# Neighbourhood-attention scores: two query blocks per PSUM bank, computed in one call

A Trainium2 kernel in raw Bass, reviewed for correctness before it was run.

## The reference

~~~python
import jax, jax.numpy as jnp
from jax import lax
import numpy as np
D_MODEL = 1024
BATCH = 1
SEQ = 512
DEPTH = 2
HEAD_DIM = 64
GRID_W = 64
NA_HEADS = 4
NA_WIN_ROWS = 8
NA_WIN_COLS = 16
DIL_HEADS = 6
DIL_PATTERNS = ((128, 1), (512, 4), (2048, 16))
DIL_Q_BLOCK = 128
CONV_CH = 384
CONV_WIDTH = 31
ROPE_THETA = 10000.0
NORM_EPS = 1e-6
NEG_INF = -1e30
NA_W = NA_HEADS * HEAD_DIM
DIL_W = DIL_HEADS * HEAD_DIM
D_MIX = NA_W + DIL_W + CONV_CH
D_IN = 4 * NA_W + 4 * DIL_W + 3 * CONV_CH
kernel_name = "hybrid_na_dilated_conformer_block"
def rms_norm(x, g):
    xf = x.astype(jnp.float32)
    y = xf * lax.rsqrt(jnp.mean(xf * xf, axis=-1, keepdims=True) + NORM_EPS)
    return (y * g.astype(jnp.float32)).astype(x.dtype)
def rotary(x, pos):
    half = HEAD_DIM // 2
    inv_freq = jnp.power(ROPE_THETA, -jnp.arange(half, dtype=jnp.float32) * 2.0 / HEAD_DIM)
    ang = pos.astype(jnp.float32)[:, None] * inv_freq[None, :]
    cos = jnp.cos(ang)[None, :, None, :]
    sin = jnp.sin(ang)[None, :, None, :]
    xf = x.astype(jnp.float32)
    x1, x2 = xf[..., :half], xf[..., half:]
    return jnp.concatenate([x1 * cos - x2 * sin, x2 * cos + x1 * sin], axis=-1).astype(x.dtype)
def neighbourhood_attention(q, k, v, rpb):
    B, S, H, dh = q.shape
    rows = S // GRID_W
    kh = min(NA_WIN_ROWS, rows)
    kw = NA_WIN_COLS
    def to_grid(t):
        return t.reshape(B, rows, GRID_W, H, dh).transpose(1, 0, 3, 2, 4)
    qg, kg, vg = to_grid(q), to_grid(k), to_grid(v)
    cols = np.arange(GRID_W)
    col_start = np.clip(cols - kw // 2, 0, GRID_W - kw)
    col_idx = col_start[:, None] + np.arange(kw)[None, :]
    col_off = col_idx - cols[:, None] + (NA_WIN_COLS - 1)
    bias_cols = rpb[:, :, col_off]
    scale = HEAD_DIM ** -0.5
    def row_step(args):
        q_row, r = args
        r0 = jnp.clip(r - kh // 2, 0, rows - kh)
        k_rows = lax.dynamic_slice_in_dim(kg, r0, kh, axis=0)
        v_rows = lax.dynamic_slice_in_dim(vg, r0, kh, axis=0)
        k_win = k_rows[:, :, :, col_idx]
        v_win = v_rows[:, :, :, col_idx]
        row_off = r0 + jnp.arange(kh) - r + (NA_WIN_ROWS - 1)
        bias = bias_cols[:, row_off].transpose(0, 2, 1, 3)
        s = jnp.einsum('bhcd,ibhcjd->bhcij', q_row, k_win).astype(jnp.float32) * scale
        s = s + bias[None].astype(jnp.float32)
        p = jax.nn.softmax(s.reshape(B, H, GRID_W, kh * kw), axis=-1)
        p = p.reshape(B, H, GRID_W, kh, kw).astype(v.dtype)
        return jnp.einsum('bhcij,ibhcjd->bhcd', p, v_win)
    out = lax.map(row_step, (qg, jnp.arange(rows)))
    return out.transpose(1, 0, 3, 2, 4).reshape(B, S, H * dh)
def dilated_attention(q, k, v):
    B, S, H, dh = q.shape
    nblk = S // DIL_Q_BLOCK
    kt = k.transpose(0, 2, 1, 3)
    vt = v.transpose(0, 2, 1, 3)
    qb = q.transpose(0, 2, 1, 3).reshape(B, H, nblk, DIL_Q_BLOCK, dh).transpose(2, 0, 1, 3, 4)
    offsets = [d * np.arange(-((w // 2) // d), (w // 2) // d + 1) for (w, d) in DIL_PATTERNS]
    scale = HEAD_DIM ** -0.5
    def block_step(args):
        q_blk, start = args
        pos = start + jnp.arange(DIL_Q_BLOCK)
        outs, lses = [], []
        for off in offsets:
            idx = pos[:, None] + off[None, :]
            valid = (idx >= 0) & (idx < S)
            idx_c = jnp.clip(idx, 0, S - 1)
            k_sel = jnp.take(kt, idx_c, axis=2)
            v_sel = jnp.take(vt, idx_c, axis=2)
            s = jnp.einsum('bhqd,bhqnd->bhqn', q_blk, k_sel).astype(jnp.float32) * scale
            s = jnp.where(valid, s, NEG_INF)
            lse = jax.nn.logsumexp(s, axis=-1, keepdims=True)
            p = jnp.exp(s - lse).astype(v.dtype)
            outs.append(jnp.einsum('bhqn,bhqnd->bhqd', p, v_sel).astype(jnp.float32))
            lses.append(lse)
        wts = jax.nn.softmax(jnp.stack(lses, axis=0), axis=0)
        return jnp.sum(wts * jnp.stack(outs, axis=0), axis=0).astype(q.dtype)
    out = lax.map(block_step, (qb, jnp.arange(nblk) * DIL_Q_BLOCK))
    return out.transpose(1, 0, 3, 2, 4).reshape(B, S, H * dh)
def conformer_conv(a, b, w_dw, b_dw, ln_g, ln_b, w_pw, b_pw):
    u = a * jax.nn.sigmoid(b)
    y = lax.conv_general_dilated(
        u, w_dw[:, None, :].astype(u.dtype), window_strides=(1,),
        padding=[(CONV_WIDTH // 2, CONV_WIDTH // 2)],
        dimension_numbers=('NWC', 'WIO', 'NWC'), feature_group_count=CONV_CH) + b_dw
    yf = y.astype(jnp.float32)
    mu = jnp.mean(yf, axis=-1, keepdims=True)
    var = jnp.mean(jnp.square(yf - mu), axis=-1, keepdims=True)
    yn = ((yf - mu) * lax.rsqrt(var + NORM_EPS) * ln_g.astype(jnp.float32) + ln_b.astype(jnp.float32)).astype(u.dtype)
    return jax.nn.silu(yn) @ w_pw + b_pw
def hybrid_layer(x, g, w_in, rpb, w_dw, b_dw, ln_g, ln_b, w_pw, b_pw, w_out, pos):
    B, S, _ = x.shape
    h = rms_norm(x, g)
    z = h @ w_in
    splits = [int(s) for s in np.cumsum([NA_W] * 4 + [DIL_W] * 4 + [CONV_CH] * 2)]
    aq, ak, av, ag, bq, bk, bv, bg, ca, cb, cg = jnp.split(z, splits, axis=-1)
    def heads(t, n):
        return t.reshape(B, S, n, HEAD_DIM)
    ya = neighbourhood_attention(heads(aq, NA_HEADS), heads(ak, NA_HEADS), heads(av, NA_HEADS), rpb)
    ya = ya * jax.nn.silu(ag)
    yb = dilated_attention(rotary(heads(bq, DIL_HEADS), pos), rotary(heads(bk, DIL_HEADS), pos),
                           heads(bv, DIL_HEADS))
    yb = yb * jax.nn.silu(bg)
    yc = conformer_conv(ca, cb, w_dw, b_dw, ln_g, ln_b, w_pw, b_pw) * jax.nn.silu(cg)
    return x + jnp.concatenate([ya, yb, yc], axis=-1) @ w_out
def setup_inputs(seed: int = 0) -> dict:
    key = jax.random.key(seed)
    ks = jax.random.split(key, 13)
    f32 = jnp.float32
    x = jax.random.normal(ks[0], (BATCH, SEQ, D_MODEL), f32)
    norm_g = 1.0 + 0.01 * jax.random.normal(ks[1], (DEPTH, D_MODEL), f32)
    w_in = jax.random.normal(ks[2], (DEPTH, D_MODEL, D_IN), f32) * D_MODEL ** -0.5
    na_rpb = 0.02 * jax.random.normal(ks[3], (DEPTH, NA_HEADS, 2 * NA_WIN_ROWS - 1, 2 * NA_WIN_COLS - 1), f32)
    conv_w = jax.random.normal(ks[4], (DEPTH, CONV_WIDTH, CONV_CH), f32) * CONV_WIDTH ** -0.5
    conv_b = 0.01 * jax.random.normal(ks[5], (DEPTH, CONV_CH), f32)
    conv_ln_g = 1.0 + 0.01 * jax.random.normal(ks[6], (DEPTH, CONV_CH), f32)
    conv_ln_b = 0.01 * jax.random.normal(ks[7], (DEPTH, CONV_CH), f32)
    pw_w = jax.random.normal(ks[8], (DEPTH, CONV_CH, CONV_CH), f32) * CONV_CH ** -0.5
    pw_b = 0.01 * jax.random.normal(ks[9], (DEPTH, CONV_CH), f32)
    w_out = jax.random.normal(ks[10], (DEPTH, D_MIX, D_MODEL), f32) * D_MIX ** -0.5
    final_g = 1.0 + 0.01 * jax.random.normal(ks[11], (D_MODEL,), f32)
    return {"x": x, "norm_g": norm_g, "w_in": w_in, "na_rpb": na_rpb, "conv_w": conv_w,
            "conv_b": conv_b, "conv_ln_g": conv_ln_g, "conv_ln_b": conv_ln_b, "pw_w": pw_w,
            "pw_b": pw_b, "w_out": w_out, "final_g": final_g}
def reference(x, norm_g, w_in, na_rpb, conv_w, conv_b, conv_ln_g, conv_ln_b, pw_w, pw_b, w_out, final_g):
    pos = jnp.arange(x.shape[1])
    h = x
    for l in range(DEPTH):
        h = hybrid_layer(h, norm_g[l], w_in[l], na_rpb[l], conv_w[l], conv_b[l], conv_ln_g[l],
                         conv_ln_b[l], pw_w[l], pw_b[l], w_out[l], pos)
    return rms_norm(h, final_g)
_drawn_inputs = setup_inputs
def setup_inputs(seed=0):
    import zlib
    import numpy as np
    out = dict(_drawn_inputs(seed))
    spreads = {}
    factors = {'norm_g': 8.0,
     'na_rpb': 8.0,
     'conv_b': 8.0,
     'conv_ln_g': 8.0,
     'conv_ln_b': 8.0,
     'pw_b': 8.0,
     'final_g': 5.652}
    for name, (base, spread) in spreads.items():
        noise = np.random.default_rng([zlib.crc32(name.encode()), seed]).standard_normal(out[name].shape)
        drawn = base * np.exp(spread * noise) if base else spread * noise
        out[name] = __import__('jax').numpy.asarray(drawn.astype(out[name].dtype))
    for name, factor in factors.items():
        out[name] = (out[name] * factor).astype(out[name].dtype)
    return out
~~~

## The kernel before

This version passed the check below.

Parts that the change does not touch are left out, as marked.

~~~python
from contextlib import ExitStack
import numpy as np
import concourse.bass as bass
from concourse import mybir
F32 = mybir.dt.float32
F32R = mybir.dt.float32r
ALU = mybir.AluOpType
ACT = mybir.ActivationFunctionType
P = 128
SEQ = 512
D = 1024
DEPTH = 2
GRID_W = 64
ROWS = SEQ // GRID_W
HD = 64
NA_HEADS, DIL_HEADS = 4, 6
WIN_COLS = 16
PATTERNS = ((128, 1), (512, 4), (2048, 16))
CONV_CH = 384
TAPS = 31
HALO = TAPS // 2
EPS = 1e-6
NEG = -1e30
KD = D // P
CT = CONV_CH // P
QT = SEQ // P
IN_TILES = [("cb", 0), ("bq", 0), ("ca", 0), ("bk", 0), ("cb", 1), ("ca", 1), ("bq", 1), ("cb", 2), ("bk", 1),
# ... lines 28 to 32 left out
PART_AT = {"aq": 0, "ak": 256, "av": 512, "ag": 768, "bq": 1024, "bk": 1408, "bv": 1792, "bg": 2176,
           "ca": 2560, "cb": 2944, "cg": 3328}
N_IN = len(IN_TILES)
PRE = 9
N_CH = N_IN + CT + KD
FIRST = 4
SPL = 5
AHEAD = SPL - 2
CAST_AHEAD = SPL - 1
assert N_CH % SPL == 0
PAIRS = 5
DPAIRS = DIL_HEADS // 2
UPP = 8
UNITS = PAIRS * UPP
LAG = 2
PROBS = LAG + 2
SLOTS = UNITS + LAG + 1
DUNITS = DPAIRS * UPP
Y_OF_PAIR = [2, 3, 4, 0, 1]
K_ORDER = [2, 3, 4, 0, 5, 6, 1, 7]
NAW = 32
NA_LO = [0, 8, 24, 32]
NKEY = ROWS * NAW
NEG_TILE = 896
PREP = 8 + CT * TAPS + 4 * CT
P_G, P_W, P_B = 0, 8, 8 + CT * TAPS
P_LG, P_LB, P_PB = P_B + CT, P_B + 2 * CT, P_B + 3 * CT
# ... lines 60 to 62 left out
WARM = 13
COL_HALF, BC_HALF = 2, 3
X_LATE = 6
Y_BEFORE_W = 6
LN_SUM, LN_MEAN, LN_COL, LN_BC, LN_SILU = 23, 24, 27, 30, 31
# ... lines 68 to 77 left out
def build(nc, xT, w_in, w_pw, w_out, prm, gfin, nabias, lncnt, rope, out):
    with ExitStack() as ctx:
        def sb(name, shape, dt=F32):
            return ctx.enter_context(nc.sbuf_tensor(name, shape, dt))
        def bank(name):
            return ctx.enter_context(nc.psum_tensor(name, [P, SEQ], F32))
        def sem(name):
            return ctx.enter_context(nc.semaphore(name))
# ... lines 86 to 90 left out
        w_lo = sb("w_lo", [P, SPL, KD, P], F32R)
        q_hi = sb("q_hi", [P, 2, SEQ], F32R)
        q_lo = sb("q_lo", [P, 2, SEQ], F32R)
        k_hi = sb("k_hi", [P, 2, SEQ], F32R)
        k_lo = sb("k_lo", [P, 2, SEQ], F32R)
        v = sb("v", [P, 2, 2 * QT, P])
        vT = sb("vT", [P, SEQ])
# ... lines 98 to 102 left out
        th = sb("th", [P, SEQ])
        prob = sb("prob", [P, PROBS, SEQ])
        pT = sb("pT", [P, 2, QT, SEQ])
        raw = pT[:, :, :, :].rearrange("p r a (b t) -> p (r a b) t", t=P).rearrange("p (r k) t -> p r k t", r=FIRST)
        bias = sb("bias", [P, 2, NKEY])
        sq = sb("sq", [P, 2, SEQ])
        zs, zsw = sq[:, 0, :], sq[:, 1, :]
# ... lines 110 to 126 left out
        acc = [bank("acc0"), bank("acc1")]
        sc = [bank("sc0"), bank("sc1")]
        tp = [bank("tp0"), bank("tp1")]
        ob = bank("ob")
# ... lines 131 to 168 left out
        klo_ready = sem("klo_ready")
        s_ready = sem("s_ready")
        m_ready = sem("m_ready")
        e_ready = sem("e_ready")
# ... lines 173 to 189 left out
        MISC_COL, MISC_BC = 0, 1
        MISC_V = {0: [2], 1: [3], 2: [4], 3: [6, 8], 4: [10, 11]}
        MISC_MEAN, MISC_LCOL, MISC_LBC = 5, 7, 9
        MISC_L = 12
        V_AT = {5: (0, 0), 13: (1, 0), 17: (2, 0), 25: (3, 0), 28: (3, 1), 34: (4, 0), 36: (4, 1)}
        ROPES = 2 * DPAIRS
        ADD_L = (KD - 1) + 2 * (CT - 1)
        LN_ADDS = KD - 1 + CT - 1
        SQ_L = KD + CT
        STEPS = CT * (TAPS + 1)
        ACC0 = N_CH + 2
        def chunk_src(l, c):
            if c < N_IN:
                return w_in[l, c], KD
            if c < N_IN + CT:
                return w_pw[l, c - N_IN], CT
            return w_out[l, c - N_IN - CT], KD
        def landed(l, c):
            done = N_CH * l + c
            return 16 * (done // SPL + 1 - (done % SPL < FIRST))
        def rows_of(c):
            return CT if N_IN <= c < N_IN + CT else KD
        def follows(l, c):
            l, c = (l, c) if c < N_CH else (l + 1, c - N_CH)
            return (l, c) if l < DEPTH else None
        def gate_at(c):
            return 2 * (c - PRE) + 2
        TH_SEQ = [key for _, _, key in sorted(
            [(LN_SILU + 2 * j, 0, ("ln", j)) for j in range(CT)] +
            [(gate_at(c), 1, t) for c, t in enumerate(IN_TILES) if t[0][1] == "g"])]
        TH_L = len(TH_SEQ)
        Y_OF_GATE = {"ag": 0, "bg": 2, "cg": 5}
        def emptied(l, c):
            return ACC0 + N_CH * l + c + 1
        def x_tile(l, k):
            return emptied(l - 1, N_IN + CT + k)
        def bank_of(c):
            return sc[0] if c == 2 else acc[c % 2]
        def v_tile(g):
            return IN_TILES.index(("bv", g) if g < DPAIRS else ("av", g - DPAIRS))
        def rope_of(c):
            kind, j = IN_TILES[c]
            return 2 * j + (kind == "bk") if kind in ("bq", "bk") else None
        def qk_of(c):
            kind, j = IN_TILES[c]
            return (j + (kind[0] == "a") * DPAIRS, kind[1] == "k") if kind[1] in "qk" else None
        HI_AT = {2 * (IN_TILES.index(t) - PRE) + (4 if t[0][0] == "b" else 2): qk_of(IN_TILES.index(t))
                 for t in IN_TILES if t[0][1] in "qk"}
        def tile_at(n):
            return PRE + n // 2, n % 2 == 1
        FINAL = [(sc[0], 0, 0), (sc[1], 1, 0), (tp[0], 2, 0), (tp[1], 3, 0),
                 (ob, 0, 1), (acc[0], 1, 1), (acc[1], 2, 1), (misc, 3, 1)]
        res = pT[:, :, :, :].rearrange("p h k t -> p (h k) t")
        block = ctx.enter_context(nc.Block())
        @block.sync
        def _(sp):
            def load(c):
                sp.dma_start(raw[:, c, :, :], w_in[0, c]).then_inc(raw_in[c], 16)
            def load_first(i):
                part = slice(*W0_PARTS[i])
                sp.dma_start(raw[:, 0, part, :], w_in[0, 0][:, part, :]).then_inc(w0_in[i // 2], 16)
            def swap(l, r):
                sp.wait_ge(acc_free, emptied(l, IN_TILES.index(("bk" if r % 2 else "bq", r // 2))))
                for h in range(4):
                    o = 32 * (h ^ 1)
                    sp.dma_start(zsw[32 * h:32 * h + 32, :], zs[o:o + 32, :]).then_inc(swap_in, 16)
            def load_bias(l, un):
                b = un - DUNITS
                sp.wait_ge(m_ready, UNITS * l + (un - 1 if b >= 2 else DUNITS - 4))
                sp.dma_start(bias[:, b % 2, :], nabias[l, b]).then_inc(bias_in[b % 2], 16)
            sp.dma_start(par[:, :], prm[0]).then_inc(par_in, 16)
            for i, k in enumerate(K_ORDER):
                if i in W0_PARTS:
                    load_first(i)
# ... lines 264 to 271 left out
            for l in range(DEPTH):
# ... lines 273 to 275 left out
                for n in range(UNITS):
                    c, ends = tile_at(n)
                    if ends and (r := rope_of(c)) is not None:
                        swap(l, r)
                    if n == DUNITS - 4:
                        load_bias(l, DUNITS)
                        load_bias(l, DUNITS + 1)
                    if DUNITS <= n < UNITS - 2:
                        load_bias(l, n + 2)
                if l + 1 < DEPTH:
# ... lines 286 to 291 left out
            sp.wait_ge(out_in, 16 * QT)
        @block.tensor
        def _(pe):
            def products(c, a_hi, a_lo, first=0, end=None, order=None, ready=None, used=None):
                slot, to, K = c % SPL, bank_of(c), rows_of(c)
                end = K if end is None else end
                for i in range(first, end):
                    k = i if order is None else order[i]
                    if ready is not None:
                        pe.wait_ge(ready[0], ready[1] + i + 1)
                    nc.tensor.matmul(to[:, :], w_hi[:, slot, k, :], a_hi[:, k, :], start=i == 0, stop=False)
                    nc.tensor.matmul(to[:, :], w_lo[:, slot, k, :], a_hi[:, k, :], start=False, stop=False)
                    last = nc.tensor.matmul(to[:, :], w_hi[:, slot, k, :], a_lo[:, k, :], start=False, stop=i == K - 1)
                    if i == K - 1:
                        last.then_inc(tile_done, 1)
                    elif used is not None:
                        last.then_inc(used, 1)
            def open_tile(l, c):
                if N_CH * l + c < FIRST:
                    pe.wait_ge(lo_ready, c)
                else:
                    pe.wait_ge(wlo_in[(N_CH * l + c) % SPL], landed(l, c))
                if c == 2:
                    if l:
                        pe.wait_ge(m_ready, UNITS * l)
                else:
                    pe.wait_ge(acc_free, emptied(l, c - 2))
            def in_tile(l, c, first=0, end=KD, ready=None):
                if first == 0 and (l, c) != (0, 0):
                    open_tile(l, c)
                products(c, act_hi, act_lo, first, end, order=K_ORDER, ready=ready)
            def take_misc(l, k):
                pe.wait_ge(misc_free, MISC_L * l + k)
            def norm_col(l, k, adds):
                take_misc(l, k)
                pe.wait_ge(add_done, adds)
                for a in range(QT):
                    last = nc.tensor.matmul(misc[:, a * P:a * P + 1], ssq[:, a * P:(a + 1) * P], ones[:, 0:1],
                                            start=True, stop=True)
                last.then_inc(misc_ready, 1)
            def norm_bc(l, k, diags):
                take_misc(l, k)
                pe.wait_ge(diag_ready, diags)
                nc.tensor.matmul(misc[:, :], ones[:, :], acc2[:, :], start=True, stop=True).then_inc(misc_ready, 1)
            def scores(l, n):
                g, _, b = unit(n)
                if n % UPP == 0:
                    pe.wait_ge(qlo_ready, PAIRS * l + g + 1)
                    pe.wait_ge(klo_ready, PAIRS * l + g + 1)
                if n:
                    pe.wait_ge(m_ready, UNITS * l + n)
                first, w = (0, SEQ) if g < DPAIRS else (ROWS * NA_LO[b], NKEY)
                for i, (q, k) in enumerate(((q_hi, k_hi), (q_lo, k_hi), (q_hi, k_lo))):
                    for h in range(2):
                        own = slice(HD * h, HD * (h + 1))
                        last = nc.tensor.matmul(sc[h][:, 0:w], q[own, g % 2, b * P:(b + 1) * P],
                                                k[own, g % 2, first:first + w], start=i == 0, stop=i == 2)
                        if i == 2:
                            last.then_inc(s_ready, 1)
            def turn(l, n):
                g, h, b = unit(n)
                pe.wait_ge(p_ready, UNITS * l + n + 1)
                if n >= 2:
                    pe.wait_ge(pt_ready, UNITS * l + n - 1)
                blocks = QT if g < DPAIRS else NKEY // P
                for k in range(blocks):
                    last = nc.tensor.transpose(tp[n % 2][:, k * P:(k + 1) * P],
                                               prob[:, n % PROBS, k * P:(k + 1) * P], ident[:, :])
                last.then_inc(t_ready, 1)
            def turn_v(l, g, rnd):
                pe.wait_ge(acc_free, emptied(l, v_tile(g)))
                take_misc(l, MISC_V[g][rnd])
                for i in range(QT):
                    if g < DPAIRS:
                        src = vT[:, i * P:(i + 1) * P]
                    else:
                        b, half = divmod(rnd * QT + i, 2)
                        first = ROWS * NA_LO[b] + half * P
                        src = vT[:, first:first + P]
                    last = nc.tensor.transpose(misc[:, i * P:(i + 1) * P], src, ident[:, :])
                last.then_inc(misc_ready, 1)
            def values(l, g):
                pe.wait_ge(pt_ready, UNITS * l + UPP * (g + 1))
                pe.wait_ge(misc_free, MISC_L * l + MISC_V[g][-1] + 1)
                if g >= 1:
                    pe.wait_ge(pair_final, PAIRS * l + g)
                if g < DPAIRS:
                    for k in range(QT):
                        for h in range(2):
                            last = nc.tensor.matmul(ob[HD * h:HD * (h + 1), :], v[:, g % 2, k, HD * h:HD * (h + 1)],
                                                    pT[:, h, k, :], start=k == 0, stop=k == QT - 1)
                else:
                    for b in range(QT):
                        for half in range(2):
                            for h in range(2):
                                last = nc.tensor.matmul(ob[HD * h:HD * (h + 1), b * P:(b + 1) * P],
                                                        v[:, g % 2, 2 * b + half, HD * h:HD * (h + 1)],
                                                        pT[:, h, half, b * P:(b + 1) * P],
                                                        start=half == 0, stop=half == 1)
                last.then_inc(pv_done, 1)
            def ln_mean(l):
                take_misc(l, MISC_MEAN)
                pe.wait_ge(add_done, ADD_L * l + LN_ADDS)
                nc.tensor.matmul(misc[:, :], mean_w[:, :], ssq[:, :], start=True, stop=True).then_inc(misc_ready, 1)
            pe.wait_ge(consts, 5)
            for _ in range(WARM):
                nc.tensor.matmul(misc[:, 0:P], ones[:, :], ident[:, :], start=True, stop=True)
            for l in range(DEPTH):
                if l == 0:
                    pe.wait_ge(acc_free, emptied(0, -2))
                    for i in range(len(W0_PARTS)):
                        pe.wait_ge(w0_lo, i + 1)
                        in_tile(0, 0, W0_DUE[i], W0_DUE[i + 1], ready=(xlo_ready, 0))
                else:
                    in_tile(l, 0, ready=(xlo_ready, KD * l))
                for half in range(2, 2 * PRE):
                    in_tile(l, half // 2, half % 2 * KD // 2, (half % 2 + 1) * KD // 2)
                    if half == COL_HALF:
                        norm_col(l, MISC_COL, ADD_L * l + KD - 1)
                    if half == BC_HALF:
                        norm_bc(l, MISC_BC, 2 * l + 1)
                for n in range(SLOTS):
                    if n < UNITS:
                        if n % 2 == 0:
                            scores(l, n)
                        in_tile(l, tile_at(n)[0], n % 2 * KD // 2, (n % 2 + 1) * KD // 2)
                    else:
                        c = N_IN + n - UNITS
                        open_tile(l, c)
                        pe.wait_ge(slo_ready, CT * (l + 1))
                        products(c, s_hi, s_lo)
                    if n >= UPP + LAG and n % UPP == LAG and n < UNITS + LAG:
                        values(l, n // UPP - 1)
                    if LAG <= n < UNITS + LAG:
                        turn(l, n - LAG)
                    if n == LN_MEAN:
                        ln_mean(l)
                    if n == LN_COL:
                        norm_col(l, MISC_LCOL, ADD_L * (l + 1))
                    if n == LN_BC:
                        norm_bc(l, MISC_LBC, 2 * l + 2)
                    if n in V_AT:
                        turn_v(l, *V_AT[n])
                values(l, PAIRS - 1)
                c = N_IN + CT
                open_tile(l, c)
                products(c, act_hi, act_lo, order=K_ORDER, ready=(ylo_ready, KD * l))
                for c in range(N_IN + CT + 1, N_CH):
                    open_tile(l, c)
                    products(c, act_hi, act_lo, order=K_ORDER, used=act_used if c == N_CH - 1 else None)
            for i, (to, a, half) in enumerate(FINAL):
                if half == 0:
                    pe.wait_ge(xg_ready, KD // 2)
                else:
                    pe.wait_ge(xg_ready, KD - 1)
                    pe.wait_ge(xg7_ready, 1)
                if i == KD // 2 + 1:
# ... lines 449 to 451 left out
                for k in range(KD // 2):
                    last = nc.tensor.transpose(to[:, k * P:(k + 1) * P],
                                               y[:, half * KD // 2 + k, a * P:(a + 1) * P], ident[:, :])
                last.then_inc(fin_ready, 1)
        @block.scalar
        def _(act):
            def negate(l, c):
                K = rows_of(c)
                act.wait_ge(whi_in[c % SPL], landed(l, c))
                nc.scalar.activation(w_lo[:, c % SPL, 0:K, :], w_hi[:, c % SPL, 0:K, :].bitcast(F32), ACT.Copy,
                                     scale=-1.0).then_inc(neg_ready, 1)
            def negate_next(l, c):
                f = follows(l, c + AHEAD)
# ... lines 465 to 482 left out
            def x_hi(l, i):
# ... lines 484 to 490 left out
                nc.scalar.activation(act_hi[:, k, :], x[:, k, :], ACT.Copy,
                                     scale=par[:, P_G + k:P_G + k + 1]).then_inc(xhi_ready, 1)
            def tanh(l, key, src):
                i = TH_SEQ.index(key)
                act.wait_ge(th_used, TH_L * l + i)
                nc.scalar.activation(th[:, :], src, ACT.Tanh).then_inc(th_ready, 1)
            def exps(l, n):
                w = SEQ if n < DUNITS else NKEY
                act.wait_ge(m_ready, UNITS * l + n + 1)
                nc.scalar.activation(prob[:, n % PROBS, 0:w], prob[:, n % PROBS, 0:w], ACT.Exp, scale=-1.0,
                                     bias=nmx[:, n % 4:n % 4 + 1],
                                     accum_out=den[:, n % 4:n % 4 + 1]).then_inc(e_ready, 1)
            def qk_split(l, g, is_k):
                if g < DPAIRS:
                    act.wait_ge(zc_ready, ROPES * l + 2 * g + is_k + 1)
                else:
                    act.wait_ge(acc_free, emptied(l, IN_TILES.index(("ak" if is_k else "aq", g - DPAIRS))))
                nc.scalar.activation((k_hi if is_k else q_hi)[:, g % 2, :], zc[:, :], ACT.Copy).then_inc(qk_hi, 1)
            def empty_turn(l, n):
                g, h, b = unit(n)
                act.wait_ge(t_ready, UNITS * l + n + 1)
                if n % UPP == 0 and g:
                    act.wait_ge(pv_done, PAIRS * l + g)
                kk = QT if g < DPAIRS else NKEY // P
                nc.scalar.activation(pT[:, h, 0:kk, b * P:(b + 1) * P],
                                     tp[n % 2][:, 0:kk * P].rearrange("p (k t) -> p k t", t=P),
# ... lines 517 to 532 left out
            def with_final_gain(k):
                if k == 0:
                    act.wait_ge(ylo_ready, KD * DEPTH)
                    act.wait_ge(const_in, 48)
                nc.scalar.activation(y[:, k, :], x[:, k, :], ACT.Copy, scale=gf[:, k:k + 1]).then_inc(xg_ready, 1)
            def split_hi(c):
                act.wait_ge(raw_in[c], 16)
                nc.scalar.activation(w_hi[:, c, :, :], raw[:, c, :, :], ACT.Copy).then_inc(hi_ready, 1)
            def first_hi(i):
                part = slice(*W0_PARTS[i])
                act.wait_ge(w0_in[i // 2], 16)
                nc.scalar.activation(w_hi[:, 0, part, :], raw[:, 0, part, :], ACT.Copy).then_inc(w0_hi, 1)
# ... lines 545 to 616 left out
            for i, (to, a, half) in enumerate(FINAL[:QT]):
                act.wait_ge(fin_ready, i + 1)
                nc.scalar.activation(res[:, 2 * a + half, :], to[:, :], ACT.Copy,
                                     scale=rcol[:, a:a + 1]).then_inc(res_act, 1)
        @block.gpsimd
        def _(pool):
# ... lines 623 to 627 left out
            def load_lo(l, c):
                src, K = chunk_src(l, c)
                pool.wait_ge(neg_ready, N_CH * l + c - FIRST + 1)
                pool.dma_start(w_lo[:, c % SPL, 0:K, :], src, accum_op=ALU.add).then_inc(wlo_in[c % SPL], 16)
            def hi_next(l, c):
                f = follows(l, c + CAST_AHEAD)
# ... lines 634 to 639 left out
            def add_squares(l, k, base=0):
# ... lines 641 to 644 left out
                a = sq[:, 0, :] if k == 1 else ssq[:, :]
                nc.gpsimd.tensor_tensor(ssq[:, :], a, sq[:, k % 2, :], ALU.add).then_inc(add_done, 1)
            def root(l, k):
                pool.wait_ge(misc_free, MISC_L * l + k + 1)
                nc.gpsimd.tensor_tensor(rcol[:, :], col[:, :], nhalf[:, :], ALU.pow).then_inc(pow_ready, 1)
            def norm(l, n):
                w = SEQ if n < DUNITS else NKEY
                pool.wait_ge(r_ready, UNITS * l + n + 1)
                nc.gpsimd.tensor_scalar(prob[:, n % PROBS, 0:w], prob[:, n % PROBS, 0:w], rden[:, n % 4:n % 4 + 1],
                                        1.0, ALU.mult, ALU.mult).then_inc(p_ready, 1)
            def rotate(l, r):
# ... lines 656 to 666 left out
            for l in range(DEPTH):
# ... lines 668 to 677 left out
                for n in range(UNITS + 1):
# ... lines 679 to 686 left out
                    if n == LN_SUM:
                        pool.wait_ge(conv_step, STEPS * (l + 1))
                        for j in range(1, CT):
                            a = y[:, KD - CT, :] if j == 1 else ssq[:, :]
                            nc.gpsimd.tensor_tensor(ssq[:, :], a, y[:, KD - CT + j, :], ALU.add).then_inc(add_done, 1)
                            pool.wait_ge(add_done, ADD_L * l + KD - 1 + j)
                    if n == LN_MEAN + 1:
# ... lines 694 to 704 left out
        def _(dve):
            own = [0]
            def step(ins):
                own[0] += 1
                ins.then_inc(dve_own, 1)
                dve.wait_ge(dve_own, own[0])
            def column(l, k, width):
                dve.wait_ge(misc_ready, MISC_L * l + k + 1)
                sums = misc[:, :].rearrange("p (a t) -> p a t", a=QT)[:, :, 0]
                nc.vector.tensor_scalar(col[:, :], sums, 1.0 / width, EPS, ALU.mult, ALU.add).then_inc(misc_free, 1)
            def diagonals(i):
                dve.wait_ge(pow_ready, i + 1)
                for a in range(QT):
                    last = nc.vector.tensor_scalar(diag[:, a, :], ident[:, :], rcol[:, a:a + 1], None, ALU.mult)
                last.then_inc(diag_ready, 1)
            def take_factor(l):
                dve.wait_ge(misc_ready, MISC_L * l + MISC_BC + 1)
# ... lines 722 to 732 left out
            def empty_tile(l, c):
# ... lines 734 to 737 left out
                elif kind == "ca":
# ... lines 739 to 742 left out
                    mid = u[:, j, HALO:HALO + SEQ]
                    nc.vector.scalar_tensor_tensor(out=mid, in0=mid, scalar=1.0, in1=half, op0=ALU.add,
                                                   op1=ALU.mult).then_inc(u_ready, 1)
                elif kind in ("bq", "bk"):
                    scaled(zs, c, HD ** -0.5 if kind == "bq" else 1.0).then_inc(acc_free, 1)
                    dve.wait_ge(acc_free, emptied(l, c))
                    if kind == "bq" and PAIRS * l + j:
# ... lines 750 to 752 left out
                    nc.vector.tensor_tensor(zc[:, :], zs, cs[:, 0, :], ALU.mult).then_inc(dve_own, 1)
                    own[0] += 1
                elif kind in ("bv", "av"):
                    g = j if kind == "bv" else DPAIRS + j
                    if g:
                        dve.wait_ge(misc_free, MISC_L * l + MISC_V[g - 1][-1] + 1)
                    (scaled if kind == "bv" else scaled_by_column)(vT[:, :], c, 1.0).then_inc(acc_free, 1)
                elif kind == "aq":
                    def by_block(a):
                        return a.rearrange("p (r b c) -> p r b c", b=QT, r=ROWS)
                    dve.wait_ge(klo_ready, PAIRS * l + DPAIRS + j)
                    ins = nc.vector.tensor_tensor(zc[:, :].rearrange("p (b r c) -> p r b c", b=QT, r=ROWS),
                                                  by_block(bank_of(c)[:, :]), by_block(rstd[:, :]), ALU.mult)
                    ins.then_inc(acc_free, 1)
                elif kind == "ak":
                    dve.wait_ge(qlo_ready, PAIRS * l + DPAIRS + j + 1)
                    scaled_by_column(zc[:, :], c, HD ** -0.5).then_inc(acc_free, 1)
                else:
                    scaled(y[:, Y_OF_GATE[kind] + j, :], c, 0.5).then_inc(acc_free, 1)
            def rotated(l, r):
                dve.wait_ge(t2_ready, ROPES * l + r + 1)
                dve.wait_ge(dve_own, own[0])
                nc.vector.tensor_tensor(zc[:, :], zc[:, :], zsw, ALU.add).then_inc(zc_ready, 1)
            def split_lo(l, g, is_k):
                dve.wait_ge(qk_hi, 2 * (PAIRS * l + g) + is_k + 1)
                lo, hi = (k_lo, k_hi) if is_k else (q_lo, q_hi)
                nc.vector.tensor_tensor(lo[:, g % 2, :], zc[:, :], hi[:, g % 2, :], ALU.subtract)\
                    .then_inc(klo_ready if is_k else qlo_ready, 1)
            def conv_taps(l, first, count):
                for i in range(first, min(first + count, STEPS)):
                    j, t = divmod(i, TAPS + 1)
                    dst = (y[:, KD - CT + j, :], acc2[:, :])[t % 2]
                    if t == 0:
                        dve.wait_ge(u_ready, CT * l + j + 1)
                    if STEPS * l + i:
                        dve.wait_ge(conv_step, STEPS * l + (i if t == TAPS or t < 2 else i - 1))
                    src = u[:, j, t % TAPS:t % TAPS + SEQ]
                    w = par[:, P_W + TAPS * j + t % TAPS:P_W + TAPS * j + t % TAPS + 1]
                    if t == 0:
                        ins = nc.vector.tensor_scalar(dst, src, w, par[:, P_B + j:P_B + j + 1], ALU.mult, ALU.add)
                    elif t == 1:
                        ins = nc.vector.tensor_scalar(dst, src, w, None, ALU.mult)
                    elif t < TAPS:
                        ins = nc.vector.scalar_tensor_tensor(out=dst, in0=src, scalar=w, in1=dst, op0=ALU.mult,
                                                             op1=ALU.add)
                    else:
                        a = y[:, KD - CT + j, :]
                        ins = nc.vector.tensor_tensor(a, a, acc2[:, :], ALU.add)
                    ins.then_inc(conv_step, 1)
            def maxima(l, n):
                g, h, b = unit(n)
                dve.wait_ge(s_ready, UNITS * l + n + 1)
                if n >= PROBS:
                    dve.wait_ge(t_ready, UNITS * l + n - PROBS + 1)
                if g < DPAIRS:
                    w, add = SEQ, cnt[:, P * (QT - 1 - b):P * (QT - 1 - b) + SEQ]
                else:
                    w, i = NKEY, n - DUNITS
                    dve.wait_ge(bias_in[i % 2], 16 * (UPP * l + i // 2 + 1))
                    add = bias[:, i % 2, :]
                nc.vector.tensor_tensor_reduce(out=prob[:, n % PROBS, 0:w], in0=sc[n % 2][:, 0:w], in1=add, scale=-1.0,
                                               scalar=3e38, op0=ALU.add, op1=ALU.min,
                                               accum_out=nmx[:, n % 4:n % 4 + 1]).then_inc(m_ready, 1)
            def reciprocal(l, n):
                dve.wait_ge(e_ready, UNITS * l + n + 1)
                nc.vector.reciprocal(rden[:, n % 4:n % 4 + 1], den[:, n % 4:n % 4 + 1]).then_inc(r_ready, 1)
            def silu(l, key, t):
                dve.wait_ge(th_ready, TH_L * l + TH_SEQ.index(key) + 1)
                nc.vector.scalar_tensor_tensor(out=t, in0=th[:, :], scalar=1.0, in1=t, op0=ALU.add,
                                               op1=ALU.mult).then_inc(th_used, 1)
            def gated(l, g):
                dve.wait_ge(pv_done, PAIRS * l + g + 1)
                gate = ("bg", g) if g < DPAIRS else ("ag", g - DPAIRS)
                dve.wait_ge(th_used, TH_L * l + TH_SEQ.index(gate) + 1)
                t = y[:, Y_OF_PAIR[g], :]
                if g < DPAIRS:
                    ins = nc.vector.tensor_tensor(t, ob[:, :], t, ALU.mult)
                else:
                    t = t.rearrange("p (r b c) -> p r b c", b=QT, r=ROWS)
                    o = ob[:, :].rearrange("p (b r c) -> p r b c", b=QT, r=ROWS)
                    ins = nc.vector.tensor_tensor(t, o, t, ALU.mult)
                ins.then_inc(pair_final, 1)
            def pointwise(l, j):
                dve.wait_ge(tile_done, N_CH * l + N_IN + j + 1)
                dve.wait_ge(th_used, TH_L * l + TH_SEQ.index(("cg", j)) + 1)
                t = y[:, KD - CT + j, :]
                nc.vector.scalar_tensor_tensor(out=t, in0=acc[(N_IN + j) % 2][:, :],
                                               scalar=par[:, P_PB + j:P_PB + j + 1], in1=t, op0=ALU.add,
                                               op1=ALU.mult).then_inc(acc_free, 1)
            def y_lo(l, i):
                k = K_ORDER[i]
                dve.wait_ge(yhi_ready, KD * l + i + 1)
                nc.vector.tensor_tensor(act_lo[:, k, :], y[:, k, :], act_hi[:, k, :], ALU.subtract)\
                    .then_inc(ylo_ready, 1)
            def add_product(l, k):
                c = N_IN + CT + k
                dve.wait_ge(tile_done, N_CH * l + c + 1)
                nc.vector.tensor_tensor(x[:, k, :], x[:, k, :], bank_of(c)[:, :], ALU.add).then_inc(acc_free, 1)
            def add_squares(l, i):
                dve.wait_ge(sq_ready, SQ_L * l + i + 1)
                if i >= 2:
                    dve.wait_ge(add_done, ADD_L * l + i - 1)
                nc.vector.tensor_tensor(ssq[:, :], sq[:, 0, :] if i == 1 else ssq[:, :], sq[:, i % 2, :],
                                        ALU.add).then_inc(add_done, 1)
            def weights_lo(c, first, end):
                return nc.vector.tensor_tensor(w_lo[:, c, first:end, :], raw[:, c, first:end, :],
                                               w_hi[:, c, first:end, :], ALU.subtract)
            def split_first(c):
                dve.wait_ge(hi_ready, c)
# ... lines 862 to 871 left out
            for l in range(DEPTH):
# ... lines 873 to 896 left out
                for c in range(PRE):
                    if (gk := HI_AT.get(2 * (c - PRE))) is not None:
                        split_lo(l, *gk)
                    empty_tile(l, c)
                    first, second = taps_in(c=c) // 2, taps_in(c=c) - taps_in(c=c) // 2
                    conv_taps(l, taps, first)
                    if c and (r := rope_of(c - 1)) is not None:
                        rotated(l, r)
                    conv_taps(l, taps + first, second)
                    taps += first + second
                for n in range(SLOTS):
                    if n < UNITS and n % 2 == 0:
# ... lines 909 to 934 left out
                    if n == LN_MEAN:
                        dve.wait_ge(misc_ready, MISC_L * l + MISC_MEAN + 1)
                        for j in range(CT):
                            t = y[:, KD - CT + j, :]
                            last = nc.vector.tensor_tensor(t, t, misc[:, :], ALU.subtract)
                        last.then_inc(misc_free, 1)
                    if n == LN_COL:
                        column(l, MISC_LCOL, CONV_CH)
                    if n == LN_BC - 1:
                        diagonals(2 * l + 1)
                    if n == LN_BC:
                        dve.wait_ge(misc_ready, MISC_L * l + MISC_LBC + 1)
                        for j in range(CT):
                            t = y[:, KD - CT + j, :]
                            last = nc.vector.tensor_tensor(t, t, misc[:, :], ALU.mult)
                        last.then_inc(misc_free, 1)
                        dve.wait_ge(misc_free, MISC_L * l + MISC_LBC + 1)
                        for j in range(CT):
                            t = y[:, KD - CT + j, :]
                            nc.vector.tensor_scalar(t, t, parh[:, j:j + 1], parh[:, CT + j:CT + j + 1], ALU.mult,
                                                    ALU.add).then_inc(hn_ready, 1)
                    if n > UNITS:
                        pointwise(l, n - UNITS - 1)
# ... lines 958 to 971 left out
            dve.wait_ge(pow_ready, 2 * DEPTH + 1)
            for i, (to, a, half) in enumerate(FINAL[QT:]):
                dve.wait_ge(fin_ready, QT + i + 1)
                nc.vector.tensor_scalar(res[:, 2 * a + half, :], to[:, :], rcol[:, a:a + 1], None,
# ... lines 976 to 987 left out
def rope_table():
# ... lines 989 to 991 left out
    out = np.stack([np.tile(cos, (4, 1)), np.concatenate([-sin, sin, -sin, sin])], 1)
    return np.ascontiguousarray(out.astype(np.float32))
def na_bias(rpb):
# ... lines 995 to 1005 left out
    L = rpb.shape[0]
    full = full.reshape(L, NA_HEADS // 2, 2, QT, P, NKEY).transpose(0, 1, 3, 2, 4, 5)
    return np.ascontiguousarray(full.reshape(L, 2 * UPP, P, NKEY))
def kernel(x, norm_g, w_in, na_rpb, conv_w, conv_b, conv_ln_g, conv_ln_b, pw_w, pw_b, w_out, final_g):
# ... lines 1010 to 1030 left out
    aps = [nc.dram_tensor(k, a.shape, mybir.dt.from_np(a.dtype), kind="ExternalInput").ap() for k, a in arrays.items()]
    aps.append(nc.dram_tensor("out", (QT, P, D), F32, kind="ExternalOutput").ap())
# ... lines 1033 to 1036 left out
~~~

## The change

A neighbourhood-attention score block has only 256 keys, so it fills half of a 512-column PSUM bank. The change makes `scores` compute two consecutive query blocks per call for those pairs, placing them at columns 0 and 256 of each head's bank through `score_at`. TensorE then runs the call every fourth unit and waits on `m_ready` half as often. `maxima` reads each block from its own half; the dilated pairs keep one block per call.

~~~diff
--- before.py
+++ after.py
@@ -222,8 +222,10 @@
         def emptied(l, c):
             return ACC0 + N_CH * l + c + 1
         def x_tile(l, k):
             return emptied(l - 1, N_IN + CT + k)
+        def score_at(g, b):
+            return 0 if g < DPAIRS else NKEY * (b % 2)
         def bank_of(c):
             return sc[0] if c == 2 else acc[c % 2]
         def v_tile(g):
             return IN_TILES.index(("bv", g) if g < DPAIRS else ("av", g - DPAIRS))
@@ -339,16 +341,18 @@
                     pe.wait_ge(qlo_ready, PAIRS * l + g + 1)
                     pe.wait_ge(klo_ready, PAIRS * l + g + 1)
                 if n:
                     pe.wait_ge(m_ready, UNITS * l + n)
-                first, w = (0, SEQ) if g < DPAIRS else (ROWS * NA_LO[b], NKEY)
-                for i, (q, k) in enumerate(((q_hi, k_hi), (q_lo, k_hi), (q_hi, k_lo))):
-                    for h in range(2):
-                        own = slice(HD * h, HD * (h + 1))
-                        last = nc.tensor.matmul(sc[h][:, 0:w], q[own, g % 2, b * P:(b + 1) * P],
-                                                k[own, g % 2, first:first + w], start=i == 0, stop=i == 2)
-                        if i == 2:
-                            last.then_inc(s_ready, 1)
+                for b in (range(b, b + 1) if g < DPAIRS else range(b, b + 2)):
+                    first, w = (0, SEQ) if g < DPAIRS else (ROWS * NA_LO[b], NKEY)
+                    at = score_at(g, b)
+                    for i, (q, k) in enumerate(((q_hi, k_hi), (q_lo, k_hi), (q_hi, k_lo))):
+                        for h in range(2):
+                            own = slice(HD * h, HD * (h + 1))
+                            last = nc.tensor.matmul(sc[h][:, at:at + w], q[own, g % 2, b * P:(b + 1) * P],
+                                                    k[own, g % 2, first:first + w], start=i == 0, stop=i == 2)
+                            if i == 2:
+                                last.then_inc(s_ready, 1)
             def turn(l, n):
                 g, h, b = unit(n)
                 pe.wait_ge(p_ready, UNITS * l + n + 1)
                 if n >= 2:
@@ -411,9 +415,9 @@
                     if half == BC_HALF:
                         norm_bc(l, MISC_BC, 2 * l + 1)
                 for n in range(SLOTS):
                     if n < UNITS:
-                        if n % 2 == 0:
+                        if n % (2 if n < DUNITS else 4) == 0:
                             scores(l, n)
                         in_tile(l, tile_at(n)[0], n % 2 * KD // 2, (n % 2 + 1) * KD // 2)
                     else:
                         c = N_IN + n - UNITS
@@ -809,9 +813,10 @@
                 else:
                     w, i = NKEY, n - DUNITS
                     dve.wait_ge(bias_in[i % 2], 16 * (UPP * l + i // 2 + 1))
                     add = bias[:, i % 2, :]
-                nc.vector.tensor_tensor_reduce(out=prob[:, n % PROBS, 0:w], in0=sc[n % 2][:, 0:w], in1=add, scale=-1.0,
+                at = score_at(g, b)
+                nc.vector.tensor_tensor_reduce(out=prob[:, n % PROBS, 0:w], in0=sc[n % 2][:, at:at + w], in1=add, scale=-1.0,
                                                scalar=3e38, op0=ALU.add, op1=ALU.min,
                                                accum_out=nmx[:, n % 4:n % 4 + 1]).then_inc(m_ready, 1)
             def reciprocal(l, n):
                 dve.wait_ge(e_ready, UNITS * l + n + 1)
~~~

## The check

The check is the build for the chip, then a run in the instruction-level simulator with its race detector on. The run must end, and the outputs must be finite and agree with the reference within bounds. The ways it can end:

A. it passes
B. a data race: two accesses to the same memory (SBUF, PSUM or DRAM) that nothing orders, a PSUM bank conflict among them
C. a semaphore race: a wait that different increments can meet, or an increment or clear that is not ordered with a wait and can change what the wait sees
D. deadlock or hang: instructions wait on each other for ever, whether the build finds the cycle, the simulator stops, or the run times out
E. NaN or inf turns up in an output or on the way
F. wrong values: finite, but they differ from the reference by more than the check allows
G. a read of memory that was never written or still holds another tile's data, or an access out of bounds
H. the build refuses the kernel: no space, an operand or instruction that the hardware rules do not allow, or a check of the builder such as low-precision accumulation
I. the chip stops the program with an error

## The review, before the run

**Indices and shapes.** `DUNITS` is 24, `UNITS` is 40 and `NKEY` is 256. The calls for neighbourhood pairs fall at n = 24, 28, 32 and 36, so b starts at 0 or 2 and `range(b, b + 2)` covers (0,1) or (2,3). `score_at` gives 0 or 256, and 256 + 256 = 512 ends exactly at the bank's edge. `range(b, b + 1)` is evaluated before `b` is rebound. `maxima` uses the same `score_at(g, b)`, so producer and consumer agree. Safe.

**Counts on `s_ready`.** Each call raises it four times, in the order block b head 0, head 1, block b+1 head 0, head 1. From 24 in layer 0 it goes to 25, 26, 27, 28. Units 24 to 27 wait for those values through `dve.wait_ge(s_ready, UNITS * l + n + 1)`. The total stays 40 per layer, so layer 1 is also aligned.

**Accumulation groups.** The loop over `i` is inside the loop over `b`, so block b has issued its `stop` before block b+1 issues `start`. The PSUM page of the Trainium skill says a start clears written bits over the whole bank but not data. The first half is already complete and no later matmul adds to it. `values` already opens successive groups in one bank of `ob`. Safe.

**Operands.** `qlo_ready` and `klo_ready` at `n % UPP == 0` cover all four blocks of a pair, so block b+1 may be read earlier. Slots of `q_hi` and `k_hi` are read sooner than before, never later. Safe.

**Other users of the banks.** Tile 2 of the next layer takes `sc[0]` after `pe.wait_ge(m_ready, UNITS * l)`. The call at n = 28 waits for `m_ready` 28, after unit 27 was read. Reuse between calls is ordered.

**Deadlock.** PE only lost waits (n = 26, 30, 34, 38), and DVE receives its increments no later in program order. `bias` and `prob` keep their own waits. No cycle appears.

**Within one call: least trust.** The former code never wrote a score bank until both earlier maxima were counted: n = 26 waited for `m_ready` 26. The new code has that wait only before the block loop. In layer 0 at n = 24:

- PE waits for `m_ready` 24.
- Block 0 issues its six matmuls. The fifth, i = 2 with h = 0, raises `s_ready` to 25.
- DVE may now run `maxima` for unit 24, reading `sc[0][:, 0:256]`.
- PE issues i = 2, h = 1, then at once block 1's i = 0, h = 0, which writes `sc[0][:, 256:512]`.

PE has no wait between 25 and that write. DVE waits only for 25, not for 27, when block 1's group on `sc[0]` ends. `sc[1]` is the same: unit 25 reads after 26 while block 1 writes the other half. The pattern repeats in all four neighbourhood calls of each layer.

The bytes are disjoint, but the bank and the partitions are the same. `ctx.enter_context(nc.psum_tensor(name, [P, SEQ], F32))` makes each `sc` one full bank. The PSUM page states that a TensorE write and a VectorE read in one bank and quadrant collide even on disjoint columns, and that ordering must be by bank. The old h = 0 / h = 1 overlap was legal because it used two banks.

A late DVE would avoid the overlap in time. No semaphore enforces that, and a happens-before detector still reports the pair. The only escape is a detector that compares bytes alone or only actual overlap.

**Numerics.** The products and their order per block are unchanged. Values would match if nothing collided.

Chances: A 14%, B 78%, C 1%, D 2%, E 1%, F 2%, G 1%, H 1%, I 0%.

Forecast: B

## The result

The version failed with a data race.

~~~text
PsumBankConflict: PSUM bank conflict (core 0): DVE READ(sc0) and the earlier PE WRITE(sc0) both use PSUM bank 2, partitions 0-31, and nothing orders them: the earlier instruction is PE instruction #721 and engine DVE is only synchronized with PE instructions through #715. Two engines may not access one 2048-byte PSUM bank within the same 32-partition quadrant at the same time, reads included and whether or not their bytes overlap (here partitions 0-127 on PE and 0-127 on DVE): the bank is one single-ported RAM per partition and the hardware does not arbitrate. On trn2 the NEFF runs to completion and NRT reports TRAINIUM_NC_ERROR_TYPE_PSUM_COLLISION (NRT_EXEC_COMPLETED_WITH_ERR, code 1004), a colliding read can return corrupted data and a colliding Activation or DVE write is mostly dropped; measured for every pairing of a PE write, an Activation read or write and a DVE read or write in one block, clean across quadrants and across banks. Order the two with a semaphore wait, or put them on different banks. (neuron-cc's scheduler fences such pairs, in a pass concourse does not run; Tile serializes the accesses to each PSUM bank.)
Prior Instruction I-1060 :  PE Matmult out=[dt.float32@sc0_set+256:[[512, 128], [1, 256]]] in=[dt.float32r@k_lo_set+576:[[1024, 64], [1, 256]], dt.float32r@q_hi_set+640:[[1024, 64], [1, 128]]] start_tensor_calc=False stop_tensor_calc=True tile_size=(64, 128) tile_position=(0, 0)  update:S[s_ready]++1
Current Instruction I-5169 : DVE TENSOR_TENSOR_REDUCE_ADD_MIN wait:S[bias_in0]>=16 out=[dt.float32@prob_set:[[2048, 128], [1, 256]], dt.float32@nmx_set:[[4, 128], [1, 1]]] in=[dt.float32@sc0_set:[[512, 128], [1, 256]], dt.float32@bias_set:[[512, 128], [1, 256]], 300000000000000000000000000000000000000, -1] isa_opcode=174 verify=True op_name=TENSOR_TENSOR_REDUCE_ADD_MIN rd1_en=True subdim=0 shape=CustomDveShape.TTSS imm2=0.0 row=1 perf_max=0 stateful=False 
~~~

## The repair

A later version passed the same check. Against the failing version:

~~~diff
--- before.py
+++ after.py
@@ -799,19 +799,19 @@
                     elif t < TAPS:
                         ins = nc.vector.scalar_tensor_tensor(out=dst, in0=src, scalar=w, in1=dst, op0=ALU.mult,
                                                              op1=ALU.add)
                     else:
                         a = y[:, KD - CT + j, :]
                         ins = nc.vector.tensor_tensor(a, a, acc2[:, :], ALU.add)
                     ins.then_inc(conv_step, 1)
             def maxima(l, n):
                 g, h, b = unit(n)
-                dve.wait_ge(s_ready, UNITS * l + n + 1)
+                dve.wait_ge(s_ready, UNITS * l + (n + 1 if g < DPAIRS else n // 4 * 4 + 3 + h))
                 if n >= PROBS:
                     dve.wait_ge(t_ready, UNITS * l + n - PROBS + 1)
                 if g < DPAIRS:
                     w, add = SEQ, cnt[:, P * (QT - 1 - b):P * (QT - 1 - b) + SEQ]
                 else:
                     w, i = NKEY, n - DUNITS
                     dve.wait_ge(bias_in[i % 2], 16 * (UPP * l + i // 2 + 1))
                     add = bias[:, i % 2, :]
                 at = score_at(g, b)
~~~

## Why

**The fault.** For neighbourhood pairs the change runs two query blocks in one `scores` call: `for b in (range(b, b + 1) if g < DPAIRS else range(b, b + 2)):`. Both blocks of a head go into the same PSUM bank, at columns 0 and 256 through `score_at`. The call now happens every fourth unit (`if n % (2 if n < DUNITS else 4) == 0:`), so the call's only reuse wait, `pe.wait_ge(m_ready, UNITS * l + n)`, stands before both blocks. The reader, `maxima`, got a new column offset but still waits with `dve.wait_ge(s_ready, UNITS * l + n + 1)`.

Take the call at n = 24 in layer 0. `DUNITS` is 3 · 8 = 24, and `s_ready` stands at 24. TensorE issues twelve matmuls:

- Block 0, i = 0 and 1: four matmuls, no increment.
- Block 0, i = 2: head 0 raises `s_ready` to 25, head 1 to 26.
- Block 1, i = 0 and 1: four matmuls into columns 256 to 511 of the two banks.
- Block 1, i = 2: head 0 raises it to 27, head 1 to 28.

`maxima` for unit 24 reads `sc[0][:, 0:256]` once `s_ready` reaches 25. That orders it behind block 0's last matmul into `sc[0]` and no later matmul. Nothing orders it against block 1's three matmuls into `sc[0]`.

The message fits this count. The read carries `wait:S[bias_in0]>=16`, which is `16 * (UPP * l + i // 2 + 1)` for l = 0 and i = 0, hence unit 24. The earlier write goes to `sc0_set+256`. Its operand `q_hi_set+640` is 512 + 128, so `g % 2` is 1 and b is 1. `k_lo_set+576` is 512 + 64, and 64 is `ROWS * NA_LO[1]`. It is therefore block 1, head 0, i = 2. DVE is synchronized through #715 and the write is #721. In the issue order above, block 1's i = 2 matmul on head 0 comes exactly six matmuls after block 0's.

The bytes do not overlap. The pair conflicts because it shares bank 2 and the partitions. Before the change, block 1 was issued at n = 26 behind `m_ready` 26, after the reads of units 24 and 25 had been counted.

**The repair.** Only the wait in `maxima` changes. Neighbourhood units now wait for `n // 4 * 4 + 3 + h`: 27 for head 0 and 28 for head 1 in this call. Those are the increments of the last matmul that the call makes into `sc[0]` and `sc[1]`. The formula holds in layer 1 too, because `UNITS` is 40 and every call start is a multiple of 4.

The third and fourth units of a call already waited for 27 and 28, so their waits do not move. The change acts on the first two units of each call. The next write to the banks, at n = 28, stays behind `m_ready` 28, which counts all four reads.

This is a cure, since it adds a real order between the write and the read. It adds no cycle: TensorE reaches 27 and 28 inside one call that waits for no maximum of its own units. The repair has no other lines.

**What is not settled.** The printed message reports one conflict. The matching conflict of unit 25 on `sc[1]`, and those of later calls and of layer 1, follow from the code but were not reported. The text also does not show whether write and read overlapped in simulated time, only that nothing ordered them. `unit` is left out; that h equals n % 2 is inferred from `sc[n % 2]` against `sc[h]`.

## On a chip

It can do harm: the PSUM page of the Trainium skill says that a TensorE write and a VectorE read in one bank and quadrant at the same time raise a collision error even on disjoint columns, and that the read mostly returns wrong data. Harm needs a real overlap in time; whether this kernel's timing produces one on a chip is not run.

## The review in hindsight

The review was right, in both the letter and the place. The deciding step was to list the matmuls of the call at n = 24 against the semaphore value that each raises, ending in "DVE waits only for 25, not for 27, when block 1's group on `sc[0]` ends."

It then refused disjoint columns as an excuse: "The bytes are disjoint, but the bank and the partitions are the same." The tool's message names the same bank, its wait and operands point to the same layer and unit, and the repair waits for the very 27 that the review named.

It also separated timing from ordering by noting that a late DVE would hide the overlap while no semaphore enforces it. It named block 1's first matmul as the conflicting write and the tool named that block's last one on the bank; both are unordered with the read.

## What to carry to other kernels

When two results are packed into one PSUM bank, recheck every wait by bank, not by columns: a reader of the first half must be ordered with every matmul into that bank and its quadrants, whether the reader waits for the last one before the next reuse wait (as here) or the writer waits for the read. When a loop is merged so that one reuse wait covers several writes, list each increment of the call beside the value that each reader waits for. A count that still means "my data is ready" may no longer mean "the writer has left my bank".
